# A change to a kernel

A Trainium2 kernel in raw Bass. Each change is traced through the code before it is run; then its result is given, and at the end why.

## The inputs

From the reference program:

~~~python
D_MODEL = 1024
BATCH = 1
SEQ = 128
DEPTH = 1
DEC_BATCH = 1
DEC_SEQ = 1024
PAST_LEN = 128
GRID_W = 64
CHUNK = 128
EPS = 1e-6
SSD_HEADS = 8
SSD_HEADDIM = 64
SSD_WIDTH = SSD_HEADS * SSD_HEADDIM
SSD_GROUPS = 2
SSD_STATE = 128
SSD_CONV = 5
XBC_DIM = SSD_WIDTH + 2 * SSD_GROUPS * SSD_STATE
RET_HEADS = 8
RET_KDIM = 64
RET_VDIM = 64
RET_QK_WIDTH = RET_HEADS * RET_KDIM
RET_V_WIDTH = RET_HEADS * RET_VDIM
ROPE_BASE = 10000.0
MIX_WIDTH = SSD_WIDTH + RET_V_WIDTH
PROJ_WIDTH = SSD_WIDTH + XBC_DIM + 2 * SSD_HEADS + 2 * RET_QK_WIDTH + 2 * RET_V_WIDTH
PEER_HEADS = 8
PEER_NKEYS = 128
PEER_EXPERTS = PEER_NKEYS * PEER_NKEYS
PEER_QDIM = 256
PEER_HALF = PEER_QDIM // 2
PEER_TOPK = 16
PEER_BLOCK = 128
kernel_name = 'hybrid_ssd_retention_peer_diffusion_step'
~~~

The reference program's inputs, by name, type and shape:

~~~text
x_prompt: float32 [1, 128, 1024]
x_sample: float32 [1, 1024, 1024]
state_ssd_fwd: float32 [1, 1, 8, 64, 128]
state_ssd_bwd: float32 [1, 1, 8, 64, 128]
state_ret_fwd: float32 [1, 1, 8, 64, 64]
state_ret_bwd: float32 [1, 1, 8, 64, 64]
c: float32 [1, 1024]
c_ctx: float32 [1024]
w_mod: float32 [1, 1024, 6144]
b_mod: float32 [1, 6144]
ln1_w: float32 [1, 1024]
w_in: float32 [1, 1024, 3600]
conv_w: float32 [1, 5, 1024]
conv_b: float32 [1, 1024]
dt_bias_f: float32 [1, 8]
dt_bias_b: float32 [1, 8]
a_log_f: float32 [1, 8]
a_log_b: float32 [1, 8]
d_skip: float32 [1, 8]
ssm_norm_w: float32 [1, 512]
ret_logit_f: float32 [1, 8]
ret_logit_b: float32 [1, 8]
ret_gn_w: float32 [1, 512]
ret_gn_b: float32 [1, 512]
w_out: float32 [1, 1024, 1024]
ln2_w: float32 [1, 1024]
peer_wq: float32 [1, 1024, 2048]
peer_keys: float32 [1, 8, 2, 128, 128]
peer_u: float32 [1, 16384, 1024]
peer_v: float32 [1, 16384, 1024]
lnf_w: float32 [1024]
~~~

## The kernel

This version passes the check below. Parts that the changes do not touch are left out, as marked.

~~~python
from contextlib import ExitStack
import numpy as np
import concourse.bass as bass
from concourse import mybir
F32 = mybir.dt.float32
F32R = mybir.dt.float32r
U32 = mybir.dt.uint32
ALU = mybir.AluOpType
ACT = mybir.ActivationFunctionType
AXX = mybir.AxisListType.X
UPTO = 99
P = 128
D = 1024
# ... lines 14 to 18 left out
TE = DENSE * P
# ... lines 20 to 29 left out
NKEY = 128
# ... lines 31 to 34 left out
class Chain:
    def __init__(self, eng, sem):
        self.eng, self.sem, self.base, self.n, self.per = eng, sem, 0, 0, None
    def step(self, n):
# ... lines 39 to 43 left out
        assert self.n == self.per
# ... lines 45 to 51 left out
def new_sem(nc, ctx, name, sems):
    sems.append(ctx.enter_context(nc.semaphore(name)))
# ... lines 54 to 72 left out
        sem = lambda n: new_sem(nc, ctx, n, sems)
# ... lines 74 to 138 left out
        sem = lambda n: new_sem(nc, ctx, f"nt{v}_{n}", sems)
# ... lines 140 to 222 left out
def twin(nc, ctx, name, shape):
    off = nc.sbuf_base
    assert off % 32 == 0
    whole = ctx.enter_context(nc.sbuf_tensor(name, shape, F32))
    return whole, nc.alloc_sbuf_tensor_at(name + "_rest", shape, F32R, offset=off)
def project_in(nc, g):
# ... lines 229 to 235 left out
    with ExitStack() as ctx:
        sb = lambda n, s, d=F32: ctx.enter_context(nc.sbuf_tensor(n, s, d))
        sems = []
        sem = lambda n: new_sem(nc, ctx, f"pi_{n}", sems)
# ... lines 240 to 418 left out
        def _(dve):
            dve.sem_inc(pre_free, 2)
            dve.sem_inc(acc_free, 2)
            def rest_x(n, s):
                dve.wait_ge(wx_hi_ready, n + 1)
                dve.tensor_tensor(wx_lo[s][:], wx[s][:], f(wx_hi[s][:]), ALU.subtract).then_inc(wx_lo_ready, 1)
            def rest_t(j):
                dve.wait_ge(wt_hi_ready, j + 1)
                dve.tensor_tensor(wt_lo[j % 2][:], wt[j % 2][:], f(wt_hi[j % 2][:]), ALU.subtract).then_inc(wt_lo_ready, 1)
            for q in range(T // TG):
                cols = slice(q * TG, (q + 1) * TG)
                dve.wait_ge(h_hi_ready, q + 1)
                dve.tensor_tensor(g.hT_lo[:, :, cols], g.hT[:, :, cols], f(h_hi[:, :, cols]), ALU.subtract).then_inc(h_lo_ready, 1)
# ... lines 432 to 478 left out
def decay_terms(nc, g):
    with ExitStack() as ctx:
        sb = lambda n, s, d=F32: ctx.enter_context(nc.sbuf_tensor(n, s, d))
        sems = []
        sem = lambda n: new_sem(nc, ctx, f"dc_{n}", sems)
# ... lines 484 to 489 left out
        loaded, x_ready, u_ready, w_ready, l_ready, a_ready = (sem(n) for n in ("ld", "x", "u", "w", "l", "a"))
# ... lines 491 to 509 left out
        def _(act):
            act.wait_ge(loaded, 6 * 16)
            act.activation(alog[:], alog[:], ACT.Exp).then_inc(a_ready, 1)
# ... lines 513 to 531 left out
        def _(dve):
# ... lines 533 to 541 left out
            own.link(dve.tensor_scalar(c[:], w[:], 1.0, None, ALU.subtract))
# ... lines 543 to 552 left out
            dve.wait_ge(a_ready, 1)
# ... lines 554 to 562 left out
            own.link(dve.tensor_tensor(g.NC[:, 0:NT], lnd[:], cum[:, 0:NT], ALU.subtract))
            own.link(dve.tensor_tensor(c[:], g.ps[2][:, 0:16 * NR].rearrange("p (r c) -> p r c", r=NR), cum[:], ALU.subtract))
# ... lines 565 to 596 left out
def chunk_terms(nc, g):
    QK, V = slice(0, 2 * W_), 2 * W_
    with ExitStack() as ctx:
        sb = lambda n, s, d=F32: ctx.enter_context(nc.sbuf_tensor(n, s, d))
        sems = []
        sem = lambda n: new_sem(nc, ctx, f"ch_{n}", sems)
# ... lines 603 to 612 left out
        (rot_ready, x_turned, q_turned, k_turned, xB_ready, qT_ready, kT_ready, seg_done, dec_ready, vw_ready, xwf_ready, xwb_ready,
         skip_ready, sr_done, Mr_ready, M_ready, bw_done, fw_done, state_ready, cf_copied, y_done, r_done, y_ready, r_ready, states_out, chain) = (
            sem(n) for n in ("rot", "xT", "qT", "kT", "xB", "qTr", "kTr", "seg", "dec", "vw", "xwf", "xwb", "skip", "sr", "Mr", "M",
# ... lines 616 to 694 left out
        def _(dve):
# ... lines 696 to 699 left out
            def turn(n):
# ... lines 701 to 711 left out
                dve.tensor_tensor(v4(rot[s][:], 0), v4(rp[:], 0), v4(rt[:], 0), ALU.subtract)
# ... lines 713 to 752 left out
        def _(pe):
# ... lines 754 to 777 left out
            for n in range(NT):
# ... lines 779 to 792 left out
                def states(xw, vw, x_bank, r_bank):
# ... lines 794 to 796 left out
                    for h in range(HEADS):
                        cols = slice(h * HD, (h + 1) * HD)
                        mm = pe.matmul(g.ps[r_bank][0:HD, cols], rot[s][:, W_ + h * HD:W_ + (h + 1) * HD], vw[:, cols], start=True, stop=True)
# ... lines 800 to 816 left out
def mix_tokens(nc, g):
    with ExitStack() as ctx:
# ... lines 819 to 821 left out
        sem = lambda n: new_sem(nc, ctx, f"mx_{n}", sems)
# ... lines 823 to 947 left out
        def _(dve):
# ... lines 949 to 967 left out
            def chain_of(n):
# ... lines 969 to 988 left out
                link(dve.tensor_tensor(h8(r), h8(r), heads_bcast(mean[:]), ALU.subtract))
# ... lines 990 to 1109 left out
def score_lists(nc, g):
    CH = ((0, GT * P), (GT * P, GT * P + TE // 2), (GT * P + TE // 2, T))
    f = lambda ap: ap.bitcast(F32)
    with ExitStack() as ctx:
        sb = lambda n, s, d=F32: ctx.enter_context(nc.sbuf_tensor(n, s, d))
        sems = []
        sem = lambda n: new_sem(nc, ctx, f"sl_{n}", sems)
# ... lines 1117 to 1177 left out
        def _(pool):
            for j in range(NL):
                pool.wait_ge(w_hi_ready, j + 1)
                pool.tensor_tensor(w_lo[j % 2][:], w[j % 2][:], f(w_hi[j % 2][:]), ALU.subtract).then_inc(w_lo_ready, 1)
            for e in range(2):
                pool.wait_ge(g.u_hi_ready, e + 1)
                pool.tensor_tensor(g.u_lo[e][:], g.uw[e][:], f(g.u_hi[e][:]), ALU.subtract).then_inc(g.u_lo_ready, 1)
        @block.vector
        def _(dve):
            own = Chain(dve, chain)
            for k in range(KD):
                few, many = halves(k)
                dve.wait_ge(h_hi_ready, k + 1)
                dve.tensor_tensor(hg_lo[:, k, :], few, f(hg_hi[:, k, :]), ALU.subtract)
                dve.tensor_tensor(g.h_lo[:, k, :], many, f(g.h_hi[:, k, :]), ALU.subtract).then_inc(h_lo_ready, 1)
# ... lines 1193 to 1235 left out
NE = NKEY
# ... lines 1237 to 1258 left out
def hidden_and_gates(nc, g):
# ... lines 1260 to 1262 left out
    with ExitStack() as ctx:
        sb = lambda n, s, d=F32: ctx.enter_context(nc.sbuf_tensor(n, s, d))
        sems = []
        sem = lambda n: new_sem(nc, ctx, f"hg_{n}", sems)
# ... lines 1267 to 1297 left out
        def _(sp):
# ... lines 1299 to 1309 left out
            for j0, j1, freed, base in ((0, H1 // 2 - 1, u_lo_ready, 3), (H1 // 2 - 1, H2 // 2 - 1, u_lo_mid, 3 - H1),
                                        (H2 // 2 - 1, NE // 2 - 2, u_lo_ready, 3 + H1 - H2)):
# ... lines 1312 to 1316 left out
            for e in range(NE - 4, NE):
                for b in range(2):
                    store(e, b)
            for b in range(2):
                sp.wait_ge(so_stored[b], 16 * (NE + 1))
        @block.scalar
        def _(act):
# ... lines 1324 to 1372 left out
            for e in range(H1, NE):
# ... lines 1374 to 1381 left out
                if e + 2 < NE:
# ... lines 1383 to 1389 left out
        def _(pool):
# ... lines 1391 to 1403 left out
            def low(e):
                pool.wait_ge(u_hi_ready, e + 1)
                pool.tensor_tensor(u_lo[e % 2][:], uw[e % 2][:], f(u_hi[e % 2][:]), ALU.subtract).then_inc(u_lo_ready, 1)
            for e in range(NE):
# ... lines 1408 to 1413 left out
                for n in slots_between(V1, H2 - 1, NE - 2, e):
                    gather(GT * NSEL + n)
                if e + 2 < H1 or H2 <= e + 2 < NE:
                    low(e + 2)
        @block.vector
        def _(dve):
# ... lines 1420 to 1430 left out
            def choose(t, n, many):
# ... lines 1432 to 1439 left out
                dve.tensor_tensor(topv[:, t].rearrange("p (h k) -> p h k", h=HEADS), top, top[:, :, 0:1].broadcast_to([P, HEADS, TOPK]), ALU.subtract)
# ... lines 1441 to 1460 left out
            assert n == U1
# ... lines 1462 to 1473 left out
            numbers = iota[:].unsqueeze(1).broadcast_to([P, G, P])
            def low(e):
                dve.wait_ge(u_hi_ready, e + 1)
                dve.tensor_tensor(u_lo[e % 2][:], uw[e % 2][:], f(u_hi[e % 2][:]), ALU.subtract).then_inc(u_lo_mid, 1)
            def group(r):
                s = r % R
                if r >= R:
                    dve.wait_ge(prod, 2 * (r - R) + 2)
                for i, hot in enumerate((one[s], two[s])):
                    z = dve.tensor_tensor(hot, numbers, sel3[:, i, r * G:(r + 1) * G].unsqueeze(2).broadcast_to([P, G, P]), ALU.is_equal)
                    z.then_inc(hot_ready, 1)
            low(H1)
            for p in range(PAIRS):
                many = u_rows_by(H1 + 2 * p + 1) - u_rows_by(H1 + 2 * p - 1)
                for i in range(THREE):
                    group(p * THREE + i)
                    if i and (p or i == 2):
                        low(H1 + 2 * p + i - 1)
                    n = dots(n, many * (i + 1) // THREE - many * i // THREE)
            assert n == GT * NSEL
            dve.wait_ge(gelu_done, 1)
            for q in range(GT):
                link(dve.tensor_tensor(g.dots[:, q], g.dots[:, q], g.gate01[q], ALU.mult))
            for n in range(V1):
                q, i = n % GT, n // GT
                slot, many, _ = row_slot(GT * NSEL + n)
                dve.wait_ge(row_loaded[slot], 16 * many)
                if n < GT:
                    z = dve.tensor_scalar(g.hrow[:, q], rows[slot], g.dots[:, q, i:i + 1], None, ALU.mult)
                else:
                    dve.wait_ge(added, n - GT + 1)
                    z = dve.scalar_tensor_tensor(g.hrow[:, q], rows[slot], g.dots[:, q, i:i + 1], g.hrow[:, q], ALU.mult, ALU.add)
                z.then_inc(added, 1)
        @block.tensor
        def _(pe):
            def half(e, s, b, first=False, split=u_lo_ready, base=0):
                if b == 0:
                    pe.wait_ge(split, e + (base + 1))
                if not first:
                    pe.wait_ge(act_done, e * 2 + (b - 3))
                for k in range(KD):
                    for i, (u, h) in enumerate(((u_hi, g.h_hi), (u_hi, g.h_lo), (u_lo, g.h_hi))):
                        mm = pe.matmul(g.ps[4 + 2 * s + b][:, 0:HALF], u[s][:, k, :], h[:, k, b * HALF:(b + 1) * HALF],
                                       start=(k == 0 and i == 0), stop=(k == KD - 1 and i == 2))
                mm.then_inc(s_done, 1)
            def hidden(e, s, first=False, base=0):
                half(e, s, 0, first, u_lo_ready, base)
                half(e, s, 1, first)
            def product(r, q):
                pe.wait_ge(hot_ready, r * 2 + 2)
                pe.wait_ge(pair_ready, r + 1)
                for b in range(2):
                    pe.wait_ge(copied, r * 2 + b + 1)
                    for c in range(G // 2):
                        mm = pe.matmul(g.ps[2 * (q % 2) + b][:, c * P:(c + 1) * P], one[q % R][:, b * (G // 2) + c], two[q % R][:, b * (G // 2) + c],
                                       start=True, stop=True)
                    mm.then_inc(prod, 1)
            hidden(0, 0, True)
            hidden(1, 1, True)
            with pe.Fori(1, H1 // 2) as j:
                hidden(j * 2, 0)
                hidden(j * 2 + 1, 1)
            pe.wait_ge(sel_ready, 1)
            for d in range(DENSE):
                if d >= 4:
                    pe.wait_ge(sel_copied, d - 3)
                for c, x in enumerate((idx[:, GT + d, 0], idx[:, GT + d, 1], topv[:, GT + d])):
                    mm = pe.transpose(g.ps[d % 4][:, c * P:(c + 1) * P], x, g.ident[:])
                mm.then_inc(turned, 1)
            pe.wait_ge(sel_copied, DENSE)
            with pe.Fori(0, PAIRS // 2) as m:
                for k in range(4):
                    for b in range(2):
                        i = k % 2 * 2 + b
                        if i < THREE:
                            product(m * (2 * THREE) + (k // 2 * THREE + i), k // 2 * THREE + i)
                        half(m * 4 + (H1 + k), k % 2, b, False, u_lo_mid, -H1)
            with pe.Fori(H2 // 2, NE // 2) as j:
                hidden(j * 2, 0, False, H1 - H2)
                hidden(j * 2 + 1, 1, False, H1 - H2)
# ... lines 1554 to 1559 stand in the diff
    NB, TR = NE // BL, DENSE - TP
    f = lambda ap: ap.bitcast(F32)
    with ExitStack() as ctx:
        sb = lambda n, s, d=F32: ctx.enter_context(nc.sbuf_tensor(n, s, d))
        sems = []
        sem = lambda n: new_sem(nc, ctx, f"ou_{n}", sems)
        psem = lambda n, k=RING: [sem(f"{n}{i}") for i in range(k)]
        vw, v_lo = zip(*(twin(nc, ctx, f"vw{i}", [P, D]) for i in range(RING)))
        a, a_lo = zip(*(twin(nc, ctx, f"ga{i}", [P, TE]) for i in range(RING)))
        v_hi, a_hi = ([sb(f"{n}{i}", [P, w], F32R) for i in range(RING)] for n, w in (("v_hi", D), ("a_hi", TE)))
        gt = [sb(f"gt{i}", [P, TE // CT, BL * CT]) for i in range(2)]
        acc, g2, ss = sb("acc", [P, TR, D]), sb("g2", [P, D]), sb("fnss", [P, NT])
        rows = [g.hT[:, i, 0:D] for i in range(NU)]
        x = [g.hT[:, i, 0:D] for i in range(NT - 1)] + [g.hrow[:, 1]]
# ... lines 1574 to 1580 stand in the diff
        ctx.callback(clear_sems, nc, sems)
        block = ctx.enter_context(nc.Block())
        tile_rows = lambda t: g.x1_d[t * P:(t + 1) * P, :]
        @block.sync
        def _(sp):
            def gates(j, i):
                sp.dma_start(gt[i][:], g.gates_d[:, :, bass.ds(j * BL, BL), :].rearrange("j p b t -> p j (b t)")).then_inc(g_loaded[i], 16)
            def loads(j, i):
                for k in range(BL):
                    s, one = i * BL + k, bass.ds(j * BL + k, 1)
                    sp.dma_start(vw[s][:], g.peer_v[:, one, :].rearrange("p o d -> p (o d)")).then_inc(v_loaded[s], 16)
                    sp.dma_start(a[s][:], g.s_d[one, :, :].rearrange("o p t -> p (o t)")).then_inc(a_loaded[s], 16)
            gates(0, 0)
            loads(0, 0)
            sp.wait_ge(v_loaded[1], 16)
            gates(1, 1)
            loads(1, 1)
            with sp.Fori(1, NB // 2) as m:
                for i in range(2):
                    sp.wait_ge(a_ready, m * (2 * BL) + BL * (i - 1))
                    gates(m * 2 + i, i)
                    sp.wait_ge(bank_done, m * (4 * TR) + 2 * TR * (i - 1))
                    loads(m * 2 + i, i)
            for n in range(NT):
                sp.wait_ge(fin, n + 1)
                t = FINISH[n]
                sp.dma_start(g.y_all[t * P:(t + 1) * P, :], x[t]).then_inc(stored, 16)
            sp.wait_ge(stored, 16 * NT)
        @block.scalar
        def _(act):
            act.dma_start(g2[:], bcast_rows(g.mod_d[1, 5 * D:6 * D])).then_inc(g2_in, 16)
            def ready(e, s, m):
                act.wait_ge(v_loaded[s], m * 16 + 16)
                act.activation(v_hi[s][:], vw[s][:], ACT.Copy).then_inc(v_hi_ready, 1)
                act.wait_ge(a_ready, e + 1)
                act.activation(a_hi[s][:], a[s][:], ACT.Copy).then_inc(a_hi_ready, 1)
            def root(i):
                act.wait_ge(ms_ready, i + 1)
                act.activation(ss[:, 3 * i:3 * i + 3], ss[:, 3 * i:3 * i + 3], ACT.Sqrt).then_inc(root_done, 1)
            with act.Fori(0, NE // RING - 1) as m:
                for s in range(RING):
                    ready(m * RING + s, s, m)
            for s in range(RING - 3):
                ready(NE - RING + s, s, NE // RING - 1)
            root(0)
            for s in range(RING - 3, RING):
                ready(NE - RING + s, s, NE // RING - 1)
            root(1)
# ... lines 1629 to 1640 stand in the diff
                pool.dma_start(x[t], tile_rows(t)).then_inc(first_in if t < GT else dense_in, 16)
            pool.wait_ge(first_done, 1)
            pool.dma_start(x[NT - 2], tile_rows(NT - 2)).then_inc(late_in, 16)
            pool.dma_start(lnf, bcast_rows(g.lnf)).then_inc(late_in, 16)
            pool.wait_ge(first_done, 2)
            pool.dma_start(x[NT - 1], tile_rows(NT - 1)).then_inc(late_in, 16)
        @block.vector
        def _(dve):
            own = Chain(dve, chain)
            def add_row(n):
                m = V1 + n
                q, i = m % GT, m // GT
                dve.wait_ge(row_loaded[n % NU], 16 * (n // NU + 1))
                if n >= GT:
                    dve.wait_ge(added, n - GT + 1)
                dve.scalar_tensor_tensor(g.hrow[:, q], rows[n % NU], g.dots[:, q, i:i + 1], g.hrow[:, q], ALU.mult, ALU.add).then_inc(added, 1)
            def rows_between(step, many):
                for n in range(min(VO * step // STEPS, VO), min(VO * (step + many) // STEPS, VO)):
                    add_row(n)
                return step + many
            def gated(e):
                s, i = e % RING, e // BL
                dve.wait_ge(a_loaded[s], 16 * (e // RING + 1))
# ... lines 1664 to 1671 stand in the diff
                for q in range(2):
                    dve.wait_ge(bank_done, 2 * (TR * j + t) + q + 1)
                    part = acc[:, t, q * 512:(q + 1) * 512]
                    if j == 0:
                        z = dve.tensor_copy(part, g.ps[6 + q][:])
                    else:
                        dve.wait_ge(bank_read, 2 * (TR * (j - 1) + t) + q + 3)
                        z = dve.tensor_tensor(part, part, g.ps[6 + q][:], ALU.add)
                    z.then_inc(bank_read, 1)
            def finish(c, t, y):
                own.link(dve.tensor_tensor(x[t], x[t], y, ALU.add))
                own.link(dve.tensor_tensor_reduce(y, x[t], x[t], 1.0 / D, EPS, ALU.mult, ALU.add, ss[:, c:c + 1]))
            def finish_first(q):
                y = g.hrow[:, q]
                if q == 0:
                    dve.wait_ge(g2_in, 16)
                    dve.wait_ge(first_in, 16 * (GT + 1))
                own.link(dve.tensor_tensor(y, y, g2_first if q == 0 else g2[:], ALU.mult))
                finish(q, q, y)
                dve.sem_inc(first_done, 1)
            def finish_kept(t):
                dve.wait_ge(tile_done, t + 1)
                for q in range(2):
                    z = dve.tensor_tensor(yp[t][:, q * 512:(q + 1) * 512], g.ps[2 * t + q][:], g2[:, q * 512:(q + 1) * 512], ALU.mult)
                own.link(z)
                finish(FINISH.index(GT + t), GT + t, yp[t])
            def finish_taken(t):
                take(NB - 1, t)
                dve.wait_ge(bank_read, 2 * (TR * (NB - 1) + t) + 4)
                y = acc[:, t]
                own.link(dve.tensor_tensor(y, y, g2[:], ALU.mult))
                finish(FINISH.index(GT + TP + t), GT + TP + t, y)
            def scale(i):
                dve.wait_ge(root_done, i + 1)
                own.link(dve.reciprocal(ss[:, 3 * i:3 * i + 3], ss[:, 3 * i:3 * i + 3]))
                for c in range(3 * i, 3 * i + 3):
                    t = FINISH[c]
                    dve.scalar_tensor_tensor(x[t], x[t], ss[:, c:c + 1], lnf, ALU.mult, ALU.mult).then_inc(fin, 1)
            step = 0
            for e in range(BL + 1):
                gated(e)
            for j in range(NB - 1):
                for t in range(TR):
                    take(j, t)
                    if j == NB - 3 and t == TR - 1:
                        for q in range(GT):
                            finish_first(q)
                    for e in ((1,), (2, 3), ())[t]:
                        gated(BL * (j + 1) + e)
                    step = rows_between(step, SHARE[t])
                if j < NB - 2:
                    gated(BL * (j + 2))
                    step = rows_between(step, SHARE[3])
                if j == NB - 3:
                    dve.sem_inc(ms_ready, 1)
            dve.wait_ge(late_in, 48)
            scale(0)
            dve.wait_ge(dense_in, 16 * (NT - 2 - GT))
            finish_kept(0)
            finish_taken(0)
            finish_kept(1)
            dve.sem_inc(ms_ready, 1)
            finish_taken(1)
            scale(1)
            finish_kept(2)
            finish_taken(2)
            dve.sem_inc(ms_ready, 1)
            scale(2)
        @block.tensor
        def _(pe):
            pe.sem_inc(bank_read, 2)
            def three(bank, s, t, q, start, stop):
                for i, (aa, v) in enumerate(((a_hi, v_hi), (a_hi, v_lo), (a_lo, v_hi))):
                    mm = pe.matmul(bank[:], aa[s][:, t * P:(t + 1) * P], v[s][:, q * 512:(q + 1) * 512],
# ... lines 1746 to 1752 stand in the diff
                        three(g.ps[2 * t + q], i * BL + k, t, q, first, False)
            def taken(j, i, t):
                for q in range(2):
                    pe.wait_ge(bank_read, j * (2 * TR) + (2 * t + q + 1))
                    for k in range(BL):
                        mm = three(g.ps[6 + q], i * BL + k, TP + t, q, k == 0, k == BL - 1)
                    mm.then_inc(bank_done, 1)
            def period(j, i):
                taken(j, i, 0)
                kept(j + 1, 1 - i, 0)
                taken(j, i, 1)
                kept(j + 1, 1 - i, 1)
                taken(j, i, 2)
# ... lines 1766 to 1772 stand in the diff
                        mm = three(g.ps[2 * t + q], BL + k, t, q, False, k == BL - 1)
                mm.then_inc(tile_done, 1)
            for k in range(BL):
                kept(0, 0, k, k == 0)
            with pe.Fori(0, NB // 2 - 1) as m:
                for i in range(2):
                    period(m * 2 + i, i)
            for t in range(TR):
                taken(NB - 2, 0, t)
            for t in range(TP):
                last_kept(t)
                taken(NB - 1, 1, t)
def program(nc, g, ctx):
    sb = lambda n, s, d=F32: ctx.enter_context(nc.sbuf_tensor(n, s, d))
    lasting = []
    sem = lambda n: new_sem(nc, ctx, n, lasting)
    g.pi_small, g.pi_wx, g.pi_wt = sem("pi_small"), [sem(f"pi_wx{i}") for i in range(2)], [sem(f"pi_wt{i}") for i in range(2)]
    g.hg_rows, g.ou_rows = [sem(f"hg_row{i}") for i in range(16)], [sem(f"ou_row{i}") for i in range(NU)]
    g.ch_small, g.ch_loaded = sem("ch_small"), [sem(f"ch_ld{i}") for i in range(3)]
    g.u_loaded, g.u_hi_ready, g.u_lo_ready = [sem(f"hg_ul{i}") for i in range(2)], sem("hg_uhi"), sem("hg_ulo")
    ctx.callback(clear_sems, nc, lasting)
    g.ps = [ctx.enter_context(nc.psum_tensor(f"ps{i}", [P, 512], F32)) for i in range(8)]
    g.ident = sb("ident", [P, P])
    g.gain, g.shift = sb("gain", [P, 2, KD, 2]), sb("shift", [P, 2, KD, 2])
    g.rs0 = sb("rs0", [P, 16])[:, 0:NT]
    g.hT, g.hT_lo = twin(nc, ctx, "hT", [P, KD, T])
    with nc.sbuf_tensor("X0", [P, NT, D], F32) as g.X:
        modulation(nc, g)
        norm_transpose(nc, g, 0)
    project_in(nc, g)
    with ExitStack() as mixer:
        sb = lambda n, s, d=F32: mixer.enter_context(nc.sbuf_tensor(n, s, d))
        g.DT, g.EC, g.WD, g.CD, g.NC = (sb(n, [P, NR, 16]) for n in ("DT", "EC", "WD", "CD", "NC"))
        g.SB, g.SBr = sb("SB", [P, NT + 1, W_]), sb("SBr", [HD, NT + 1, W_])
        with ExitStack() as masks:
            sb = lambda n, s, d=F32: masks.enter_context(nc.sbuf_tensor(n, s, d))
            g.cum, g.mask, g.eye = sb("cum", [P, NR, 16]), sb("mask", [P, 2, 4 * P], F32R), sb("eye", [P, P], F32R)
            g.Dret = sb("Dret", [P, HEADS, P])
            flat = g.hT[:].rearrange("p k t -> p (k t)")
            g.ch_tk = [flat[:, i * 3 * W_:(i + 1) * 3 * W_] for i in range(3)]
            g.ch_xb = [flat[:, 9 * W_ + i * D:9 * W_ + (i + 1) * D].rearrange("p (c t) -> p c t", c=KD) for i in range(3)]
            g.ch_rope, g.ch_skip = sb("rope", [P, NT, 96]), sb("skip", [P, W_])
            decay_terms(nc, g)
            chunk_terms(nc, g)
        mix_tokens(nc, g)
    with ExitStack() as peer:
        g.hrow_at = nc.sbuf_base
        g.hrow = peer.enter_context(nc.sbuf_tensor("hrow", [P, GT, D], F32))
        g.dots = peer.enter_context(nc.sbuf_tensor("dots", [P, GT, NSEL], F32))[:]
        g.pick = [g.hT[:, q, D:T].bitcast(U32) for q in range(GT)]
        g.gate01 = [g.hT[:, GT + q, D:T] for q in range(GT)]
        with ExitStack() as wide:
            sb = lambda n, s, d=F32: wide.enter_context(nc.sbuf_tensor(n, s, d))
            g.h_hi, g.h_lo = sb("h_hi", [P, KD, TE], F32R), sb("h_lo", [P, KD, TE], F32R)
            g.big_at = nc.sbuf_base
            g.big = sb("big", [P, NKEY * P])
            g.uw, g.u_hi, g.u_lo = ([sb(f"{n}{i}", [P, KD, P], d) for i in range(2)] for n, d in (("uw", F32), ("u_hi", F32R), ("u_lo", F32R)))
            g.best = g.big[:, 0:2304].rearrange("p (t h k) -> p t h k", t=NT, h=NL)
            g.place = g.big[:, 2304:4608].bitcast(U32).rearrange("p (t h k) -> p t (h k)", t=NT, h=NL)
            g.late = g.big[:, 15232:15232 + T]
            score_lists(nc, g)
            hidden_and_gates(nc, g)
        outputs(nc, g)
def rope_tables():
    nf = HD // 4
    inv = np.float32(10000.0) ** (-np.arange(nf, dtype=np.float32) / np.float32(nf))
    t = np.arange(T - P)
    out = np.zeros((T, 2, 48), np.float32)
    out[:, :, 0:32] = 1.0
    for half, pos in enumerate((t // 64, t % 64)):
        ang = (pos.astype(np.float32)[:, None] * inv[None, :]).astype(np.float32)
        out[P:, half, 0:16] = out[P:, half, 16:32] = np.cos(ang.astype(np.float64))
        out[P:, half, 32:48] = np.sin(ang.astype(np.float64))
    return np.concatenate([out[:, :, 0:32].reshape(T, 64), out[:, :, 32:].reshape(T, 32)], 1)
def kernel(**inputs):
    import concourse.bacc as bacc
    from concourse.bass_utils import run_bass_kernel_spmd
    A = {k: np.asarray(v) for k, v in inputs.items()}
    f = np.ascontiguousarray
    rows = lambda a: f(np.broadcast_to(a, (P,) + a.shape))
# ... lines 1853 to 1912 left out
~~~

## The check

Each version is built for the chip and then run in the instruction-level simulator with its race detector on. The run must end, and the outputs must be finite and agree with the reference within bounds. A version can fail by a data race, a semaphore race, a deadlock, NaN or inf, wrong values, a read of memory that it has not written, or a refusal by the build. The simulator fills memory that was never written with NaN and refuses most reads of bytes that still belong to an earlier tile.

## Change 1, to the kernel above

~~~diff
--- before.py
+++ after.py
@@ -1554,6 +1554,12 @@
 VO = GT * NSEL - V1
 SHARE = (2, 3, 5, 2)
 STEPS = sum(SHARE) * 29
+def rows_before(e):
+    if e <= 4:
+        return 0
+    j, k = (e - 5) // 4, (e - 5) % 4
+    before = (SHARE[0] if k >= 1 else 0) + (sum(SHARE[1:3]) if k == 3 else 0)
+    return min(VO * (sum(SHARE) * j + before) // STEPS, VO)
 FINISH = (0, 1, 2, 3, 6, 4, 7, 5, 8)
 def outputs(nc, g):
     RING, BL, TP = 8, 4, 3
@@ -1574,7 +1580,8 @@
         g2_first, lnf = x[NT - 2], g.hrow[:, 0]
         yp = [gt[0][:].rearrange("p j t -> p (j t)")[:, i * D:(i + 1) * D] for i in range(TP)]
         v_loaded, a_loaded, row_loaded, g_loaded = psem("vl"), psem("al"), g.ou_rows, psem("gl", 2)
-        v_hi_ready, v_lo_ready, a_ready, a_hi_ready, a_lo_ready = (sem(n) for n in ("vhi", "vlo", "a", "ahi", "alo"))
+        v_hi_ready, a_ready, a_hi_ready, a_lo_ready = (sem(n) for n in ("vhi", "a", "ahi", "alo"))
+        v_lo_even, v_lo_odd = sem("vlo_even"), sem("vlo_odd")
         bank_done, bank_read, tile_done = sem("bank"), sem("read"), sem("tile")
         added, g2_in, first_in, dense_in, late_in, first_done = (sem(n) for n in ("added", "g2", "xq", "xd", "late", "qdone"))
         ms_ready, root_done, chain, fin, stored = (sem(n) for n in ("ms", "root", "chain", "fin", "st"))
@@ -1629,12 +1636,25 @@
             root(2)
         @block.gpsimd
         def _(pool):
+            def low(e):
+                pool.wait_ge(v_hi_ready, e + 1)
+                pool.tensor_tensor(v_lo[e % RING][:], vw[e % RING][:], f(v_hi[e % RING][:]), ALU.subtract).then_inc(v_lo_odd, 1)
+            lows = {}
+            for e in range(1, NE, 2):
+                lows.setdefault(min(rows_before(e) + 4, VO), []).append(e)
+            for e in range(1, BL + 1, 2):
+                low(e)
+                lows[4].remove(e)
             pool.wait_ge(a_ready, BL + 1)
             for n in range(VO):
+                for e in lows.get(n, ()):
+                    low(e)
                 m = V1 + n
                 if n >= NU:
                     pool.wait_ge(added, n - NU + 1)
                 pool.indirect_dma_start(rows[n % NU], None, g.v_rows, bass.IndirectOffsetOnAxis(ap=g.pick[m % GT][:, m // GT:m // GT + 1], axis=0)).then_inc(row_loaded[n % NU], 16)
+            for e in lows.get(VO, ()):
+                low(e)
             pool.wait_ge(added, VO)
             pool.dma_start(g2_first, bcast_rows(g.mod_d[0, 5 * D:6 * D])).then_inc(first_in, 16)
             for t in range(NT - 2):
@@ -1664,8 +1684,9 @@
                 dve.wait_ge(g_loaded[i % 2], 16 * (i // 2 + 1))
                 by = a[s][:].rearrange("p (j t) -> p j t", t=CT)
                 dve.tensor_tensor(by, by, gt[i % 2][:, :, (e % BL) * CT:(e % BL + 1) * CT], ALU.mult).then_inc(a_ready, 1)
-                dve.wait_ge(v_hi_ready, e + 1)
-                dve.tensor_tensor(v_lo[s][:], vw[s][:], f(v_hi[s][:]), ALU.subtract).then_inc(v_lo_ready, 1)
+                if e % 2 == 0:
+                    dve.wait_ge(v_hi_ready, e + 1)
+                    dve.tensor_tensor(v_lo[s][:], vw[s][:], f(v_hi[s][:]), ALU.subtract).then_inc(v_lo_even, 1)
                 dve.wait_ge(a_hi_ready, e + 1)
                 dve.tensor_tensor(a_lo[s][:], a[s][:], f(a_hi[s][:]), ALU.subtract).then_inc(a_lo_ready, 1)
             def take(j, t):
@@ -1746,7 +1767,7 @@
                                    start=(start and i == 0), stop=(stop and i == 2), skip_group_check=True)
                 return mm
             def kept(j, i, k, first=False):
-                pe.wait_ge(v_lo_ready, j * BL + (k + 1))
+                pe.wait_ge(v_lo_odd if k % 2 else v_lo_even, j * (BL // 2) + (k // 2 + 1))
                 pe.wait_ge(a_lo_ready, j * BL + (k + 1))
                 for t in range(TP):
                     for q in range(2):
@@ -1766,7 +1787,8 @@
                 kept(j + 1, 1 - i, 2)
                 kept(j + 1, 1 - i, 3)
             def last_kept(t):
-                pe.wait_ge(v_lo_ready, NE)
+                pe.wait_ge(v_lo_even, NE // 2)
+                pe.wait_ge(v_lo_odd, NE // 2)
                 pe.wait_ge(a_lo_ready, NE)
                 for q in range(2):
                     for k in range(BL):
~~~

### Trace

1. The diff, hunk by hunk.
 - Hunk 1 adds `rows_before(e)`, host arithmetic on `VO`, `SHARE` and `STEPS`.
 - Hunk 2 replaces the semaphore `v_lo_ready` by `v_lo_even` and `v_lo_odd`.
 - Hunk 3 gives gpsimd a `low(e)` writing `v_lo[e % RING]` for odd e. Two run before `pool.wait_ge(a_ready, BL + 1)`, the rest are interleaved with the gathers, and those under key `VO` run after the gather loop.
 - Hunk 4 keeps the vector engine's `v_lo` subtraction for even e only.
 - Hunks 5 and 6 change the tensor engine's waits in `kept` and `last_kept`.

2. Constants. `NE = NKEY` = 128, `BL` = 4, `RING` = 8, so `NB` = 32. `SHARE` sums to 12 and `STEPS` = 12 * 29 = 348. `GT` is on a line left out. `scale(0)` handles c = 0..2, and only `finish_first` has filled those columns by then, which gives `GT` = 3. Hence `DENSE` = 6 and `TR` = 3. The value of `V1`, and so of `VO`, is left out.

3. `rows_before` against the vector loop. In iteration j, `gated(4j+5)` comes at step 12j, `gated(4j+6)` and `gated(4j+7)` at 12j+2, and `gated(4j+8)` at 12j+2+3+5 = 12j+10. For e = 4j+5+k the function adds 0, 2, 2, 10 for k = 0..3. The two agree, so the function gives the number of rows added before `gated(e)`.

4. Operands of the new instruction. `vw, v_lo` come from `twin`, so `v_lo[s]` occupies the bytes of `vw[s]` and the subtraction is in place, elementwise and at the same addresses. All operands are in SBUF, none in PSUM, which the Trainium skill forbids to GpSimd on its PSUM page. `score_lists` issues the same F32/F32R form on gpsimd. Core k works on its own 16 partitions, and no preceding Pool instruction writes these bytes. The operands are legal.

5. Does anything overwrite `vw[s]` too early? The scalar engine reads `vw[s]` into `v_hi[s]` and increments `v_hi_ready`. `low(e)` waits for e + 1, so that read is over. A reload for block J waits `bank_done` >= 6(J-1), meaning that `taken(J-2, ., 2)` has completed. The tensor engine completes matmuls in program order, and every `kept` of block J-2 comes before that point. Each of those waited on the low-part semaphore, so both the gpsimd write and the matmul reads precede the reload. No race here.

6. Counts in `kept`. Block j has even e = 4j, 4j+2 and odd e = 4j+1, 4j+3. For k = 0, 1 the wait is 2j+1, and for k = 2, 3 it is 2j+2. For j = 0 these are 1, 1, 2, 2; for j = 15 they are 31, 31, 32, 32; for j = 31 they are 63, 63, 64, 64. `last_kept` waits 64 on both. The keys of `lows` never decrease with e, so gpsimd's odd increments come in order of e. Each new semaphore has one incrementing engine. The counts close.

7. Start of gpsimd. Key 4 holds e = 1, 3, 5 and possibly 7. Values 1 and 3 are removed after their early issue. `low(1)` needs `v_hi_ready` 2, which needs the scalar engine past `a_ready` >= 1. `low(3)` needs `a_ready` 3. The vector engine reaches both in `gated(0)` to `gated(2)` with no gather. `low(5)` needs `a_ready` 5, from `gated(4)`, also before any row. The start runs.

8. A middle trip: can `low(e)` starve rows that the vector engine needs first? For e = 61, step 12 * 14 = 168 rows-steps precede `gated(61)`. `low(61)` needs `v_hi_ready` 62, and thus `a_ready` 61 from `gated(60)`, at step 12 * 13 + 10 = 166. Gathers up to `rows_before(61)` + 3 are already issued. Block 15's load needs `taken(13, ., 2)`, which needs only `take(13, 1)` and earlier low parts. The wait moves forward.

9. The last trips. `rows_before(125)`: j = 30, k = 0, giving VO * 360 // 348, capped to `VO`. The key of e = 125 is therefore `VO` for any `VO`, and e = 127 likewise. Both are issued by `for e in lows.get(VO, ()): low(e)`, placed before `pool.wait_ge(added, VO)` and before `pool.dma_start(g2_first, ...)`. What must happen before `low(125)` may run? It waits `v_hi_ready` >= 126.

10. The scalar side of that wait. `v_hi` for e = 125 comes from `ready(125, ...)`, after `ready(124)` has passed `act.wait_ge(a_ready, 125)`. Moreover, the `for s in range(RING - 3)` loop covers e = 120..124, then `root(0)` waits `ms_ready` >= 1, and only then does e = 125 follow. So `v_hi_ready` 126 needs both `gated(124)` and the first `dve.sem_inc(ms_ready, 1)`.

11. The vector side. `gated(BL * (j + 2))` is 124 for j = 30 - 1 = 29, after the t loop of that iteration. The first `ms_ready` increment is also at `j == NB - 3` = 29, after the t loop. Inside that loop, at t = 2, stands `finish_first(q)`, whose q = 0 call waits `dve.wait_ge(first_in, 16 * (GT + 1))`, which is 64.

12. Who raises `first_in`? The DMA of `g2_first` and the `x[t]` DMAs with t < GT, all issued by gpsimd after the `lows.get(VO)` loop. Gpsimd's own queue holds them behind `low(125)`. Is there another increment? The printed output block has none; `g2_in` is the scalar engine's separate semaphore. The DMAs are therefore never issued while `low(125)` waits.

13. The cycle: gpsimd at `low(125)` waits for the scalar engine's e = 125 copy. The scalar engine waits for `a_ready` 125 and then `ms_ready` 1. The vector engine, in `finish_first(0)` at j = 29, waits for `first_in` 64. Those DMAs stand behind `low(125)`. In the earlier order gpsimd had no such wait between the last gather and these loads: it needed only `added` = `VO`, reached by step 348, before j = 29. Nothing in the cycle depends on timing, nor on `GT` or `VO`.

14. Weighing. The buffer reuse, the split counts and the steady-state interleaving hold, and no earlier race was found. The end of the gpsimd stream closes a wait cycle on every schedule. The forecast is that all engines stop near block 29 and the run never ends.

Verdict before the run: it deadlocks (chance of passing: 3 in 100).

### Result

The version deadlocked.

~~~text
DeadlockException: Deadlock detected!
simulate(): machine quiescent with 57 timeline(s) still parked — deadlock:
  core 0 I-15475: parked on SemWait { wait: SyncWait { sync_type: semaphore, id: 225, ant_name: Some("ou_fin"), wait_mode: sem_ge_imm, wait_value: Some(1), wait_reg: None }, receive_overhead_ns: 0 }
  core 0 I-15576: parked on SemWait { wait: SyncWait { sync_type: semaphore, id: 242, ant_name: Some("ou_a"), wait_mode: sem_ge_imm, wait_value: Some(125), wait_reg: None }, receive_overhead_ns: 8 }
  core 0 I-17203: parked on SemWait { wait: SyncWait { sync_type: semaphore, id: 198, ant_name: Some("ou_vhi"), wait_mode: sem_ge_imm, wait_value: Some(126), wait_reg: None }, receive_overhead_ns: 35 }
[cut]
~~~

## Trying a fix

Step 13 found this cycle. In the message, `ou_vhi` 126 is gpsimd's wait in `low(125)`, `ou_a` 125 is the scalar engine's wait after e = 124, and `ou_fin` 1 is the output store's. The repair must issue the `first_in` loads before lows 125 and 127.

~~~diff
--- before.py
+++ after.py
@@ -1654,5 +1654,5 @@
                     pool.wait_ge(added, n - NU + 1)
                 pool.indirect_dma_start(rows[n % NU], None, g.v_rows, bass.IndirectOffsetOnAxis(ap=g.pick[m % GT][:, m // GT:m // GT + 1], axis=0)).then_inc(row_loaded[n % NU], 16)
-            for e in lows.get(VO, ()):
+            for e in lows[VO][:-2]:
                 low(e)
             pool.wait_ge(added, VO)
@@ -1665,4 +1665,6 @@
             pool.wait_ge(first_done, 2)
             pool.dma_start(x[NT - 1], tile_rows(NT - 1)).then_inc(late_in, 16)
+            for e in lows[VO][-2:]:
+                low(e)
         @block.vector
         def _(dve):
~~~

Lows through 123 need only `gated(122)`, which precedes `finish_first`. The first loads can then issue, and both `first_done` waits end before the last two lows. Those lows serve only `last_kept`; `take(30, t)` and `late_in` do not need them. Odd increments stay in order and reach 64. The remaining risk is a race or a wait on a left-out line that the deadlock hid, which seems small. Chance of passing: 91 in 100.

The patched version passed the check.

The run confirms that the order closes in the simulator; the patched version was not run on a chip. The patch cures the fault: lows 125 and 127 now follow both `first_done` waits and the issue of the late loads. `low(125)` needs `ms_ready` 1 in any case, and the vector engine raises that after the `first_done` increments. "after e = 124" should read inside `ready(124, ...)`, after its copy. "must" is too strong, since another engine could run them. "need only `gated(122)`" omits block 30's loads and the scalar copies. "serve only `last_kept`" is false: `taken(NB - 1, 1, t)` reads the same low parts, behind the waits of `last_kept`.

## Why change 1 failed

The rule, from the code, is that an instruction stream cannot pass its own unmet wait, so a wait placed ahead of a load must be satisfiable without that load. Before the change the vector engine made every low part itself, and after `pool.wait_ge(a_ready, BL + 1)` the Pool stream needed only `added` before the `first_in` loads. A chip would likely hang too (not run): the Trainium skill's page "Debugging Trainium Hangs" names unsatisfiable semaphore waits as a cause.

The trace in hindsight. The forecast was right. Steps 9 to 13 decided it, with step 9 placing `low(125)` ahead of the `first_in` loads.

Step 6 is false in "for j = 31 they are 63, 63, 64, 64": `kept` is last called for block 30, with waits 61, 61, 62, 62, and block 31 goes through `last_kept`.

Step 4 is false in "no preceding Pool instruction writes these bytes": for e of 9 or more, `low(e - 8)` wrote the same slot, on the same partitions, with a reload between.

Step 2 rested on inference for `GT`, and `VO` stayed unknown; the cycle needs neither. The patched version, which keeps the slot reuse and the split waits, supports the closings of steps 5 and 6 in the simulator.

To carry over. When work moves to an engine that also issues later loads, check the last trips: each new wait placed ahead of those loads must be satisfiable without them, followed through every engine that the wait depends on.
